# A change to a kernel

A Trainium2 kernel in raw Bass. Each change is traced through the code before it is run; then its result is given, and at the end why.

## The inputs

From the reference program:

~~~python
D_MODEL = 2048
BATCH = 1
SEQ = 256
DEPTH = 1
A_HEADS = 16
A_HEAD_DIM = 128
IDX_HEADS = 16
IDX_DIM = 64
INDEX_TOPK_MAX = 256
B_HEADS = 16
Q_LORA = 512
KV_LORA = 512
QK_NOPE = 128
QK_ROPE = 64
V_HEAD = 128
ROPE_THETA = 10000.0
D_FF = 5632
CONV_W = 3
PLE_DIM = 256
N_BRANCH = 2
Q_BLOCK = 128
DEEPNORM_ALPHA = (2.0 * DEPTH) ** 0.25
DEEPNORM_BETA = (8.0 * DEPTH) ** -0.25
LN_EPS = 1e-5
RMS_EPS = 1e-6
NEG = -1e30
SPLITS = (
    A_HEADS * A_HEAD_DIM,
    A_HEAD_DIM,
    A_HEAD_DIM,
    IDX_HEADS * IDX_DIM,
    IDX_DIM,
    IDX_HEADS,
    Q_LORA,
    KV_LORA,
    QK_ROPE,
    N_BRANCH * D_MODEL,
)
D_IN = sum(SPLITS)
kernel_name = "hybrid_dsa_mla_convffn_deepnorm_block"
_drawn_inputs = setup_inputs
def setup_inputs(seed: int = 0) -> dict:
    key = jax.random.key(seed)
    ks = jax.random.split(key, 24)
    f32 = jnp.float32
    nrm = lambda k, shape, fan_in, gain=1.0: jax.random.normal(k, shape, f32) * (gain * fan_in ** -0.5)
    L = DEPTH
    return {
        'x': jax.random.normal(ks[0], (BATCH, SEQ, D_MODEL), f32),
        'p': jax.random.normal(ks[1], (DEPTH, BATCH, SEQ, PLE_DIM), f32),
        'w_in': nrm(ks[2], (L, D_MODEL, D_IN), D_MODEL),
        'q_a_norm': 1.0 + 0.02 * jax.random.normal(ks[3], (L, Q_LORA), f32),
        'kv_a_norm': 1.0 + 0.02 * jax.random.normal(ks[4], (L, KV_LORA), f32),
        'w_uq': nrm(ks[5], (L, Q_LORA, B_HEADS, QK_NOPE + QK_ROPE), Q_LORA),
        'w_uk': nrm(ks[6], (L, KV_LORA, B_HEADS, QK_NOPE), KV_LORA),
        'w_uv': nrm(ks[7], (L, KV_LORA, B_HEADS, V_HEAD), KV_LORA),
        'w_branch_a': nrm(ks[8], (L, A_HEADS * A_HEAD_DIM, D_MODEL), A_HEADS * A_HEAD_DIM),
        'w_branch_b': nrm(ks[9], (L, B_HEADS * V_HEAD, D_MODEL), B_HEADS * V_HEAD),
        'w_o': nrm(ks[10], (L, D_MODEL, D_MODEL), D_MODEL, DEEPNORM_BETA),
        'ln1_g': 1.0 + 0.02 * jax.random.normal(ks[11], (L, D_MODEL), f32),
        'ln1_b': 0.02 * jax.random.normal(ks[12], (L, D_MODEL), f32),
        'w_up': nrm(ks[13], (L, D_MODEL, 2 * D_FF), D_MODEL),
        'conv_w': nrm(ks[14], (L, CONV_W, 2 * D_FF), CONV_W),
        'conv_b': 0.02 * jax.random.normal(ks[15], (L, 2 * D_FF), f32),
        'w_down': nrm(ks[16], (L, D_FF, D_MODEL), D_FF, DEEPNORM_BETA),
        'w_pg': nrm(ks[17], (L, D_MODEL, D_MODEL), D_MODEL),
        'b_pg': 0.02 * jax.random.normal(ks[18], (L, D_MODEL), f32),
        'w_pe': nrm(ks[19], (L, PLE_DIM, D_MODEL), PLE_DIM),
        'ln2_g': 1.0 + 0.02 * jax.random.normal(ks[20], (L, D_MODEL), f32),
        'ln2_b': 0.02 * jax.random.normal(ks[21], (L, D_MODEL), f32),
    }
def setup_inputs(seed=0):
    import zlib
    import numpy as np
    out = dict(_drawn_inputs(seed))
    spreads = {}
    factors = {'q_a_norm': 8.0,
     'kv_a_norm': 8.0,
     'ln1_g': 3.007,
     'ln1_b': 2.985,
     'conv_b': 7.559,
     'b_pg': 64.0,
     'ln2_g': 8.28,
     'ln2_b': 7.958}
    for name, (base, spread) in spreads.items():
        noise = np.random.default_rng([zlib.crc32(name.encode()), seed]).standard_normal(out[name].shape)
        drawn = base * np.exp(spread * noise) if base else spread * noise
        out[name] = __import__('jax').numpy.asarray(drawn.astype(out[name].dtype))
    for name, factor in factors.items():
        out[name] = (out[name] * factor).astype(out[name].dtype)
    return out
~~~

## The kernel

This version passes the check below. Parts that the changes do not touch are left out, as marked.

~~~python
from contextlib import ExitStack
import numpy as np
import concourse.bass as bass
from concourse import mybir
F32 = mybir.dt.float32
F32R = mybir.dt.float32r
ALU = mybir.AluOpType
ACT = mybir.ActivationFunctionType
AX_X = mybir.AxisListType.X
P = 128
S = 256
D = 2048
HEADS = 16
HD = 128
ROPE = 64
LORA = 512
TOPK = 64
FF = 5632
PLE = 256
ALPHA = 2.0 ** 0.25
LN_EPS = 1e-5
RMS_EPS = 1e-6
NEG = -1e30
SCALE_A = HD ** -0.5
SCALE_B = (HD + ROPE) ** -0.5
RING = 4
TURNS = (2, 3)
AHEAD = 3
BLK = 8
UNIT = BLK * P
DT = D // P
FT = FF // P
LT = LORA // P
N_FEAT = 20
T_KIDX, T_WIDX, T_KA, T_VA, T_QIDX, T_CQ, T_CKV = 0, 1, 2, 3, 4, 12, 16
SC = P + S
BLOCKS = ((0, 0, P), (1, P, S))
U_FEAT, U_QA, U_UQ, U_UK, U_UV = 2 * N_FEAT, 2 * DT, 12, 8, 8
U_GATE, U_BRANCH, U_O, U_PLE, U_PG, U_UP = 4 * DT, 4 * DT, 2 * DT, 4, 2 * DT, 4 * FT
U_DOWN_TILE = -(-FT // BLK)
DOWN_LAST = FT - (U_DOWN_TILE - 1) * BLK
U_BEFORE_DOWN = U_FEAT + U_QA + U_UQ + U_UK + U_UV + U_GATE + U_BRANCH + U_O + U_PLE + U_PG + U_UP
U_ALL = U_BEFORE_DOWN + U_DOWN_TILE * DT
C_CONV = 0
C_SLOPE = C_CONV + 8 * FT
C_LN1G = C_SLOPE + HEADS
C_LN1B = C_LN1G + DT
C_LN2G = C_LN1B + DT
C_LN2B = C_LN2G + DT
C_BPG = C_LN2B + DT
C_QN = C_BPG + DT
C_KVN = C_QN + LT
C_EPS = C_KVN + LT
N_PAR = C_EPS + 3
K_IDENT, K_MEAN = 0, P
K_STAY = 2 * P
K_COS, K_SIN, K_ROT, K_DUP, K_DUPROT = 0, S, 2 * S, 2 * S + P, 2 * S + 2 * P
K_EARLY = 2 * S + 3 * P
FIRST_LOADS = (("x", 0), ("w", 0), ("x", 1), ("x", 2), ("w", 1), ("x", 3), ("w", 2), ("w", AHEAD))
GRAN = 2
NG = DT // GRAN
LN_DVE, LN_POOL = range(0, 4), range(4, NG)
class Count:
    def __init__(self, start=0):
        self.base, self.k = start, 0
    @property
    def value(self):
        return self.base + self.k
    def add(self, n=1):
        self.k += n
def repeat(eng, times, body, *counts):
    starts = [c.value for c, _ in counts]
    with eng.Fori(0, times) as i:
        for (c, n), s in zip(counts, starts):
            c.base, c.k = i * n + s, 0
        body(i)
        assert all(c.k == n for c, n in counts), [(c.k, n) for c, n in counts]
    for (c, n), s in zip(counts, starts):
        c.base, c.k = s + times * n, 0
def hybrid_block(nc, stream, x_t, p_t, params, consts_stay, consts_early, masks, out):
    with ExitStack() as ctx:
        def sb(name, shape, dt=F32):
            return ctx.enter_context(nc.sbuf_tensor(name, shape, dt))
        def overlay(*items):
            with ExitStack() as phase:
                return [phase.enter_context(nc.sbuf_tensor(n, s, d)) for n, s, d in items]
        def gap(name, kib):
            return (name, [P, kib * 256], F32)
# ... lines 89 to 124 left out
        res, _, ple = overlay(("res", [P, DT, S], F32), gap("g5", 95), ("ple", [P, DT, S], F32))
# ... lines 126 to 130 left out
        bank = [ctx.enter_context(nc.psum_tensor(f"bank{i}", [P, 2 * S], F32)) for i in range(8)]
        def sem(name):
            return ctx.enter_context(nc.semaphore(name))
# ... lines 134 to 157 left out
        res_tile, sq_done, ln_mm, ln_msq, ln_mean, ln_var, ln_std, ln_rstd = (sem(n) for n in (
            "res_tile", "sq_done", "ln_mm", "ln_msq", "ln_mean", "ln_var", "ln_std", "ln_rstd"))
        ln_scaled, ln_pool, out_dve, out_act = (sem(n) for n in ("ln_scaled", "ln_pool", "out_dve", "out_act"))
        x1_hi, x1_lo, x1_kept = (sem(n) for n in ("x1_hi", "x1_lo", "x1_kept"))
        ple_read = sem("ple_read")
# ... lines 163 to 165 left out
        dve_step = sem("dve_step")
        out_done = sem("out_done")
        def chunk(g):
            return res[:, GRAN * g:GRAN * g + GRAN]
        def over_tiles(v):
            return v[:].rearrange("p (o s) -> p o s", o=1).to_broadcast([P, GRAN, S])
        def ple_bank(s, k):
            return bank[2 + (2 * s + k) % 6]
        block = ctx.enter_context(nc.Block())
        @block.sync
        def _(sp):
# ... lines 177 to 181 left out
            def load_four(i):
                for s in range(RING):
                    sp.wait_ge(lo_done, i * RING + (s - RING + 1))
                    sp.dma_start(raw[:, s], stream[i * RING + s]).then_inc(loaded[s], 16)
# ... lines 186 to 201 left out
            for n in range(NG):
                g = n // 2 + n % 2 * len(LN_DVE)
                if g in LN_DVE:
                    sp.wait_ge(out_dve, GRAN * (g + 1))
                else:
# ... lines 207 to 211 left out
        def _(pe):
            U, T = Count(), Count()
            pe.sem_inc(mm_done, 1)
            pe.sem_inc(idx_mm, 1)
            pe.sem_inc(sc_b, 1)
            pe.sem_inc(pv_mm, 1)
            def block_mm(s, c, b, x, first, last):
                w = slice(c * P, c * P + P)
                pe.matmul(bank[b][:], w_hi[:, s, w], x, start=first, stop=False)
                return pe.matmul(bank[b][:, S:2 * S], w_lo[:, s, w], x[:, 0:S], start=False, stop=last)
            def take_unit():
                pe.wait_ge(lo_done, U.value + 1)
            def take_bank(users=2, ahead=0):
                pe.wait_ge(bank_free, T.value + (3 - users + ahead))
            def unit_of_tile(s, b, x, k0, n=BLK, first=False, last=False, need=None, ahead=0):
                take_unit()
                if first:
                    take_bank(ahead=ahead)
                for c in range(n):
                    if need:
                        need(k0 + c)
                    ins = block_mm(s, c, b, x[:, k0 + c], first and c == 0, last and c == n - 1)
                ins.then_inc(mm_done, 1)
                U.add()
                if last:
                    T.add()
            def two_tiles(xs, before=None, needs=(None, None)):
                def body(i):
                    for s in range(4):
                        if before and s % 2 == 0:
                            before(i)
                        unit_of_tile(s, s // 2, xs[s // 2], BLK * (s % 2), first=s % 2 == 0,
                                     last=s % 2 == 1, need=needs[s // 2])
                return body
            def by_turns(xs, needs):
                def body(i):
                    for s in range(4):
                        unit_of_tile(s, s % 2, xs[s % 2], BLK * (s // 2), first=s < 2, last=s >= 2,
                                     need=needs[s % 2], ahead=s % 2)
                return body
            def each(sem_, n):
                def need(k):
                    if k % n == 0:
                        pe.wait_ge(sem_, k // n + 1)
                return need
            def outputs(n):
                def need(k):
                    if k % 2 == 0 and n == 1 and k >= BLK:
                        pe.wait_ge(o_lo_pool, (k - BLK) // 2 + 1)
                    elif k % 2 == 0:
                        pe.wait_ge(o_lo, k // 2 + 1 + 4 * (k // BLK) + 4 * n)
                return need
            STD = ((U, 4), (T, 2))
            x2 = (x_hl, x_hl)
            def tiles_split(sem_, start=0):
                def need(k):
                    if DT - 4 <= k < DT:
                        pe.wait_ge(sem_, k + 1 + start)
                    elif k % 4 == 0:
                        pe.wait_ge(sem_, k + 4 + start)
                return need
            def tiles_of_unit(x, k0, nk, per, after=None):
                def body(i):
                    for s in range(4):
# ... lines 276 to 286 left out
                return body
            two_tiles(x2, needs=(each(x_lo, 4), None))(0)
            repeat(pe, N_FEAT // 2 - 1, two_tiles(x2), *STD)
            pe.wait_ge(kc_in, 16)
# ... lines 291 to 299 left out
            J = Count()
            def indexer(i):
                pe.wait_ge(qi_staged, J.value + 1)
                pe.wait_ge(relu_done, 2 * J.value + 2)
                for q, c0, nk in BLOCKS:
                    for b in range(2):
                        h = slice(ROPE * b, ROPE * b + ROPE)
                        key = feat[h, T_KIDX if b == 0 else T_WIDX]
                        ins = pe.matmul(bank[4 + b][:, c0:c0 + nk], qi_st[h, q * P:q * P + P],
                                        key[:, 0:nk], start=True, stop=True)
                ins.then_inc(idx_mm, 1)
                J.add()
# ... lines 312 to 323 left out
            J = Count()
            def rotate(i, s):
                pe.wait_ge(rot_done, J.value + 1)
                pe.matmul(bank[4 + s % 2][:, 0:S], ke[:, K_ROT:K_ROT + P],
                          qp[:, i * 4 + s], start=True, stop=True).then_inc(rot_mm, 1)
                J.add()
# ... lines 330 to 386 left out
            def norm_sums(w):
                for n in range(2):
                    pe.wait_ge(bank_free, T.value + 1 + n)
                    pe.wait_ge(row_added[n], (DT - 1) * (w + 1) + 2)
                    pe.matmul(bank[n][:, 0:S], mean_of, rows[:, n], start=True, stop=False)
                for n, (done, last) in enumerate(((res_tile, res[:, DT - 1]), (sq_done, sq[:, 1]))):
                    pe.wait_ge(done, DT * (w + 1))
                    pe.matmul(bank[n][:, 0:S], mean_of, last, start=False, stop=True).then_inc(ln_mm, 1)
            def embedding_unit(s):
                take_unit()
                for t in range(4):
                    o = ple_bank(s, t // 2)[:, t % 2 * S:t % 2 * S + S]
                    for k in range(2):
                        w = slice((t * 2 + k) * P, (t * 2 + k + 1) * P)
                        pe.matmul(o, w_hi[:, s, w], p_hl[:, k, 0:S], start=k == 0, stop=False)
                        pe.matmul(o, w_hi[:, s, w], p_hl[:, k, S:2 * S], start=False, stop=False)
                        ins = pe.matmul(o, w_lo[:, s, w], p_hl[:, k, 0:S], start=False, stop=k == 1)
                ins.then_inc(mm_done, 1)
                U.add()
            repeat(pe, DT // 2, by_turns((m_hl, m_hl), needs=(tiles_split(m_lo), None)), *STD)
            pe.wait_ge(p_lo, 1)
            embedding_unit(0)
# ... lines 409 to 412 left out
            embedding_unit(3)
            repeat(pe, DT // 2, by_turns((x1_hl, x1_hl), needs=(each(x1_lo, GRAN), None)), *STD)
            repeat(pe, FT, two_tiles((x1_hl, x1_hl)), *STD)
            def down(i):
                for s in range(2 * U_DOWN_TILE):
                    t, c = divmod(s, U_DOWN_TILE)
                    lastu = c == U_DOWN_TILE - 1
                    unit_of_tile(s % RING, t, act_hl, c * BLK, DOWN_LAST if lastu else BLK,
                                 first=c == 0, last=lastu, need=tiles_split(act_lo, 1) if t == 0 else None)
            repeat(pe, DT // 2, down, (U, 2 * U_DOWN_TILE), (T, 2))
            norm_sums(1)
        @block.scalar
        def _(act):
            U, T = Count(), Count()
            act.sem_inc(relu_done, 2)
            act.sem_inc(gate_th, 2)
            def split_hi(s, n=UNIT):
                v, turn = (s + AHEAD) % RING, (s + AHEAD) // RING
                act.wait_ge(loaded[v], (U.value - s) * (16 // RING) + 16 * (turn + 1))
                act.wait_ge(mm_done, U.value + 1)
                act.activation(w_hi[:, v, 0:n], raw[:, v, 0:n], ACT.Copy).then_inc(hi_done, 1)
            def read_half(b, scale=1.0):
                act.wait_ge(mm_done, U.value + 1)
                act.wait_ge(bank_free, T.value + 1)
                act.activation(half[:, b % 2], bank[b][:, 0:S], ACT.Copy, scale=scale).then_inc(half_done, 1)
                T.add()
            def two_tiles(scale=1.0, before=None, after=None, ends=(1, 3)):
                def body(i):
                    for s in range(4):
                        split_hi(s)
                        U.add()
                        if s % 2 and before:
                            before(i)
                        if s in ends:
                            read_half(ends.index(s), scale)
                            if after:
                                after(i, ends.index(s))
                return body
            def tiles_of_unit(per, after=None):
                def body(i):
                    for s in range(4):
                        split_hi(s)
                        U.add()
                        for t in range(per):
                            read_half((2 + s * per + t) % 4)
                        if after:
                            after(s)
                return body
            STD = ((U, 4), (T, 2))
# ... lines 462 to 473 left out
            J = Count()
            def indexer(i):
                act.wait_ge(idx_mm, J.value + 2)
                for b in range(2):
                    act.wait_ge(idx_used, 2 * J.value + 1 + b)
                    act.activation(rel[:, b], bank[4 + b][:, 0:SC], ACT.Relu).then_inc(relu_done, 1)
                J.add()
            repeat(act, 4, two_tiles(before=indexer), *STD, (J, 2))
            act.wait_ge(par_in, 16)
            for n in range(2):
                act.wait_ge(rms_mm, n + 1)
                k = SCALE_B ** 2 if n == 0 else 1.0
                e = C_EPS + (2 if n == 0 else 1)
                act.activation(c_std[:, n], bank[6 + n][:, 0:S], ACT.Sqrt, scale=D / (LORA * k),
                               bias=par[:, e:e + 1]).then_inc(rms_std, 1)
            for n, t in enumerate((T_CQ, T_CKV)):
# ... lines 490 to 493 left out
            R = Count()
            def read_rotation(s):
                act.wait_ge(rot_mm, R.value + 1)
                act.wait_ge(rot_done, R.value + 1)
                act.activation(tmp[:, s % 2], bank[4 + s % 2][:, 0:S], ACT.Copy).then_inc(rot_read, 1)
                R.add()
            repeat(act, U_UQ // 4, tiles_of_unit(2), (U, 4), (T, 8))
            repeat(act, U_UK // 4, tiles_of_unit(2, after=read_rotation), (U, 4), (T, 8), (R, 4))
            def values(i):
                for s in range(4):
                    split_hi(s)
                    U.add()
                    act.wait_ge(mm_done, U.value + 1)
                    act.activation(v_mla[:, :, bass.ds(i * (4 * S) + s * S, S)],
                                   bank[s % 2][:].rearrange("p (b n) -> p b n", b=2), ACT.Copy
                                   ).then_inc(bank_free, 1)
                    T.add()
# ... lines 511 to 513 left out
            def heads(i):
                for par_ in range(2):
# ... lines 516 to 529 left out
                    act.wait_ge(bank_free, T.value + 2)
                    act.activation(gate[:, i * 4 + 2 * par_], tmp[:, 0], ACT.Tanh, scale=0.5).then_inc(gate_th, 1)
                    split_hi(3)
                    U.add()
# ... lines 534 to 537 left out
                    act.wait_ge(bank_free, T.value + 2)
                    act.activation(gate[:, i * 4 + 2 * par_ + 1], tmp[:, 1], ACT.Tanh, scale=0.5
                                   ).then_inc(gate_th, 1)
                    Hd.add()
# ... lines 542 to 554 left out
            N, A = Count(), Count()
            def squares(i, b):
                act.wait_ge(res_tile, N.value + 1)
                act.wait_ge(row_added[1], A.value + 1)
                A.add()
                act.activation(sq[:, b], res[:, i * 2 + b], ACT.Square).then_inc(sq_done, 1)
                N.add()
            def bring_sqrt_table():
                act.activation(eps_std[:], par[:, C_EPS:C_EPS + 1], ACT.Sqrt)
            def norm(w):
                act.wait_ge(ln_mean, w + 1)
                act.activation(var[:], mean[:], ACT.Square).then_inc(ln_msq, 1)
                act.wait_ge(ln_var, w + 1)
                act.activation(rstd[:], rstd[:], ACT.Sqrt, bias=par[:, C_EPS:C_EPS + 1]).then_inc(ln_std, 1)
# ... lines 569 to 572 left out
            def next_unit(s):
                split_hi(s)
                U.add()
            def keep_embedding(s):
                act.wait_ge(mm_done, first_ple + s + 2)
                for k in range(2):
                    act.activation(ple[:, 4 * s + 2 * k:4 * s + 2 * k + 2],
                                   ple_bank(s, k)[:].rearrange("p (t s) -> p t s", t=2), ACT.Copy
                                   ).then_inc(ple_read, 1)
            def x1_high(g):
                if g in LN_DVE:
                    act.wait_ge(ln_scaled, g + 1)
                    for t in range(GRAN * g, GRAN * g + GRAN):
                        act.activation(x1_hl[:, t, 0:S], res[:, t], ACT.Identity,
                                       bias=par[:, C_LN1B + t:C_LN1B + t + 1]).then_inc(x1_hi, 1)
                else:
                    act.wait_ge(ln_pool, g - LN_POOL[0] + 1)
                    t = slice(GRAN * g, GRAN * g + GRAN)
                    act.activation(x1_hl[:, t, 0:S], res[:, t], ACT.Copy).then_inc(x1_hi, GRAN)
# ... lines 592 to 607 left out
            G = Count()
            def pg_sigmoid(i, b):
                if b == 0:
                    return
                for b in range(2):
                    act.wait_ge(bank_free, T.value + 1 + b)
                    act.activation(tmp[:, b], tmp[:, b], ACT.Tanh, scale=0.5,
                                   bias=par[:, bass.ds(i * 2 + (C_BPG + b), 1)]).then_inc(pg_th, 1)
                for b in range(2):
                    act.wait_ge(pg_th, G.value + 1)
                    act.activation(tmp[:, b], tmp[:, b], ACT.Copy, scale=0.5, bias=0.5).then_inc(pg_sig, 1)
                    G.add()
            repeat(act, DT // 2, two_tiles(after=pg_sigmoid, ends=TURNS), *STD, (G, 2))
            J = Count()
            def silu_tanh(i, b):
                if b == 1:
                    act.wait_ge(cv_done, 2 * J.value + 1)
                    act.wait_ge(cv_free, J.value + 1)
                    act.activation(th[:], cv[:, 0], ACT.Tanh, scale=0.5).then_inc(th_done, 1)
                    act.wait_ge(th_done, J.value + 1)
                    act.activation(sig[:], th[:], ACT.Copy, bias=0.5, scale=0.5).then_inc(sig_done, 1)
                    J.add()
            repeat(act, FT, two_tiles(after=silu_tanh), *STD, (J, 1))
            def down(final):
                def body(i):
                    n_s = 2 * U_DOWN_TILE
                    for s in range(n_s):
                        if not (final and s + AHEAD >= n_s):
                            split_hi_down(s)
                        U.add()
                        if s % U_DOWN_TILE == U_DOWN_TILE - 1:
                            read_half(s // U_DOWN_TILE)
                            squares(i, s // U_DOWN_TILE)
                return body
            def split_hi_down(s):
                n = DOWN_LAST if (s + AHEAD) % U_DOWN_TILE == U_DOWN_TILE - 1 else BLK
                v, turn = (s + AHEAD) % RING, (s + AHEAD) // RING
                act.wait_ge(loaded[v], (U.value - s) * (16 // RING) + 16 * (turn + 1))
                act.wait_ge(mm_done, U.value + 1)
                act.activation(w_hi[:, v, 0:n * P], raw[:, v, 0:n * P], ACT.Copy).then_inc(hi_done, 1)
# ... lines 648 to 651 left out
            for g in LN_POOL:
                act.wait_ge(ln_pool, len(LN_POOL) + g - LN_POOL[0] + 1)
                for t in range(GRAN * g, GRAN * g + GRAN):
                    act.activation(res[:, t], res[:, t], ACT.Identity, scale=par[:, C_LN2G + t:C_LN2G + t + 1],
                                   bias=par[:, C_LN2B + t:C_LN2B + t + 1]).then_inc(out_act, 1)
        @block.vector
        def _(dve):
            U, T, H, V = Count(), Count(), Count(), Count()
            dve.sem_inc(bank_free, 2)
            dve.sem_inc(idx_used, 2)
            dve.sem_inc(rot_done, 2)
            dve.sem_inc(o_out, 2)
            def step(ins):
                ins.then_inc(dve_step, 1)
                V.add()
            def steps_done():
                dve.wait_ge(dve_step, V.value)
            def sub(o, a, b):
                return dve.tensor_tensor(o, a, b, ALU.subtract)
            def stt(o, a, s, b, op0, op1):
                return dve.scalar_tensor_tensor(out=o, in0=a, scalar=s, in1=b, op0=op0, op1=op1)
            def f32(ap):
                return ap.bitcast(F32)
            def split_lo(s, n=UNIT):
                v = (s + AHEAD) % RING
                dve.wait_ge(hi_done, U.value + (AHEAD + 1))
                sub(w_lo[:, v, 0:n], raw[:, v, 0:n], f32(w_hi[:, v, 0:n])).then_inc(lo_done, 1)
            def add_half(b, o, scale=1.0):
                dve.wait_ge(half_done, H.value + 1)
                stt(o, bank[b][:, S:2 * S], scale, half[:, b % 2], ALU.mult, ALU.add).then_inc(bank_free, 1)
                H.add()
                T.add()
            def tile_done():
                dve.wait_ge(bank_free, T.value + 2)
            def two_tiles(take, ends=(1, 3)):
                def body(i):
                    for s in range(4):
                        split_lo(s)
                        U.add()
                        if s in ends:
                            take(i, ends.index(s))
                return body
            STD = ((U, 4), (T, 2), (H, 2))
# ... lines 695 to 711 left out
            dve.wait_ge(bank_free, 2 + 4)
            step(dve.tensor_scalar(ka_s[:], feat[:, T_KA], SCALE_A, None, ALU.mult))
            steps_done()
            dve.sem_inc(pre_read, 1)
            step(dve.tensor_tensor(kpe[:], kpe[:], tmp[:, 0], ALU.add))
            steps_done()
            dve.sem_inc(pre_read, 1)
            J = Count()
            def q_and_indexer(i, b):
                add_half(b, qa[:, i * 2 + b])
                for e in range(2):
                    dve.wait_ge(relu_done, 2 * J.value + 3 + e)
                    dve.wait_ge(idx_used, 2 * J.value + 2 + e)
                    for q, c0, nk in BLOCKS:
                        ins = stt(score[:, c0:c0 + nk], rel[:, e, c0:c0 + nk],
                                  wix[:, q, bass.ds(i * 4 + (2 * b + e), 1)],
                                  score[:, c0:c0 + nk], ALU.mult, ALU.add)
                    ins.then_inc(idx_used, 1)
                J.add()
            repeat(dve, 4, two_tiles(q_and_indexer), *STD, (J, 2))
            dve.wait_ge(par_in, 16)
            def latent_norm(n):
                t = (T_CQ, T_CKV)[n]
                dve.wait_ge(rms_std, n + 1)
                step(dve.reciprocal(c_std[:, n], c_std[:, n]))
                steps_done()
                for k in range(LT):
                    g = (C_QN, C_KVN)[n] + k
                    stt(feat[:, t + k], feat[:, t + k], par[:, g:g + 1], c_std[:, n], ALU.mult, ALU.mult
                        ).then_inc(rms_n, 1)
            def latent_split(n):
                t, k = (T_CQ, T_CKV)[n], slice(LT * n, LT * n + LT)
                dve.wait_ge(rms_hi, n + 1)
                sub(c_hl[:, k, S:2 * S], feat[:, t:t + LT], f32(c_hl[:, k, 0:S])).then_inc(rms_lo, 1)
            latent_norm(0)
            step(dve.tensor_scalar(par[:, C_BPG:C_BPG + DT], par[:, C_BPG:C_BPG + DT], 0.5, None, ALU.mult))
            dve.wait_ge(caus_in, 16)
            dve.wait_ge(idx_used, 2 + HEADS)
            step(dve.tensor_tensor(score[:], score[:], caus[:], ALU.add))
            steps_done()
            step(dve.tensor_copy(work[:], score[:]))
            def topk_round():
                for q, c0, nk in BLOCKS:
                    steps_done()
                    dve.memset(spare[:], 0.0)
                    step(dve.max(top8[:, q], work[:, c0:c0 + nk]))
                    steps_done()
                    dve.memset(spare[:], 0.0)
                    step(dve.match_replace(out=work[:, c0:c0 + nk], in_to_replace=top8[:, q],
                                           in_values=work[:, c0:c0 + nk], imm_value=-3e38))
            def q_and_topk(first):
                def take(i, b):
                    add_half(b, qa[:, i * 2 + (DT // 2 + 2 * first + b)])
                    topk_round()
                return take
            two_tiles(q_and_topk(0))(0)
            latent_norm(1)
            two_tiles(q_and_topk(1))(0)
            latent_split(0)
            two_tiles(q_and_topk(2))(0)
            latent_split(1)
            two_tiles(q_and_topk(3))(0)
            gt, eq = rel[:, 0], rel[:, 1]
            def select(part):
                steps_done()
                if part == 0:
                    for q, c0, nk in BLOCKS:
                        c = slice(c0, c0 + nk)
                        step(dve.tensor_scalar(gt[:, c], score[:, c], top8[:, q, 7:8], None, ALU.is_gt))
                        step(dve.tensor_scalar(eq[:, c], score[:, c], top8[:, q, 7:8], None, ALU.is_equal))
                elif part == 1:
                    for q, c0, nk in BLOCKS:
                        c = slice(c0, c0 + nk)
                        step(dve.tensor_reduce(cnt[:, q:q + 1], gt[:, c], AX_X, ALU.add))
                        step(dve.tensor_tensor_scan(work[:, c], eq[:, c], eq[:, c], 0.0, ALU.add, ALU.max))
                elif part == 2:
                    step(dve.tensor_scalar(cnt[:], cnt[:], -1.0, float(TOPK), ALU.mult, ALU.add))
                    steps_done()
                    for q, c0, nk in BLOCKS:
                        c = slice(c0, c0 + nk)
                        step(stt(work[:, c], work[:, c], cnt[:, q:q + 1], eq[:, c], ALU.is_le, ALU.mult))
                else:
                    step(dve.tensor_tensor(work[:], work[:], gt, ALU.add))
                    steps_done()
                    step(dve.tensor_scalar(work[:], work[:], -1.0, -NEG, ALU.add, ALU.mult))
                    steps_done()
                    step(dve.tensor_tensor(madd[:], work[:], caus[:], ALU.add))
            R = Count()
            def rope_sum(j, b):
                dve.wait_ge(rot_mul, 2 * R.value + 2)
                dve.tensor_tensor(qp[:, j], qp[:, j], tmp[:, b], ALU.add).then_inc(rot_done, 1)
                R.add()
            def latent_tiles(base, rope, between=None):
                def body(i):
                    for s in range(4):
                        split_lo(s)
                        U.add()
                        if rope and s:
                            rope_sum(i * 4 + (s - 1), (s - 1) % 2)
                        for t in range(2):
                            add_half((2 * s + t + 2) % 4, qk[:, i * 8 + (base + 2 * s + t)])
                        if between:
                            between(s)
                    if rope:
                        rope_sum(i * 4 + 3, 1)
                return body
            latent_tiles(0, False, select)(0)
            steps_done()
            repeat(dve, U_UQ // 4 - 1, latent_tiles(8, False), (U, 4), (T, 8), (H, 8))
            repeat(dve, U_UK // 4, latent_tiles(24, True), (U, 4), (T, 8), (H, 8), (R, 4))
            def values(i):
                for s in range(4):
                    split_lo(s)
                    U.add()
                    T.add()
            repeat(dve, U_UV // 4, values, (U, 4), (T, 4))
            Hd = Count()
            dve.wait_ge(dist_in, 16)
            def gate_tile(b):
                dve.wait_ge(gate_th, G.value + 1)
                add_half(b, tmp[:, b])
                G.add()
            G = Count()
            def heads(i):
                for par_ in range(2):
                    h = Hd.value
                    split_lo(0)
                    U.add()
                    step(stt(bias[:], dist[:], par[:, bass.ds(i * 2 + (C_SLOPE + par_), 1)], madd[:],
                             ALU.mult, ALU.add))
                    steps_done()
                    dve.wait_ge(sc_a, h + 1)
                    step(dve.tensor_tensor(prob[:, 0], bank[2][:, 0:SC], bias[:], ALU.add))
                    dve.wait_ge(sc_b, h + 2)
                    step(dve.tensor_tensor(prob[:, 1], bank[3][:, 0:SC], caus[:], ALU.add))
                    steps_done()
                    for q, c0, nk in BLOCKS:
                        dve.tensor_reduce(nmx[:, :, q], prob[:, :, c0:c0 + nk], AX_X, ALU.max, negate=True
                                          ).then_inc(nmx_ready, 1)
                    split_lo(1)
                    U.add()
                    dve.wait_ge(exp_done, 4 * h + 4)
                    step(dve.reciprocal(rsm[:], sm[:]))
                    steps_done()
                    for m in range(2):
                        for q, c0, nk in BLOCKS:
                            c = 2 * m + q
                            dve.tensor_scalar(prob[:, m, c0:c0 + nk], prob[:, m, c0:c0 + nk],
                                              rsm[:, c:c + 1], None, ALU.mult).then_inc(prob_ready, 1)
                    gate_tile(0)
                    split_lo(2)
                    U.add()
                    dve.wait_ge(tr_mm, h + 1)
                    dve.wait_ge(pv_mm, h + 1)
                    dve.tensor_copy(prob_t[:, 1], bank[5][:, 0:SC]).then_inc(pt_b, 1)
                    split_lo(3)
                    U.add()
                    gate_tile(1)
                    dve.wait_ge(pv_mm, h + 2)
                    step(dve.tensor_scalar(qa[:, i * 2 + par_], bank[6 + par_][:, 0:S], 1.0, None, ALU.mult))
                    steps_done()
                    dve.tensor_scalar(qn[:, i * 2 + par_], bank[6 + par_][:, S:2 * S], 1.0, None, ALU.mult
                                      ).then_inc(o_out, 1)
                    Hd.add()
            repeat(dve, HEADS // 2, heads, (U, 8), (T, 4), (H, 4), (Hd, 2), (G, 4), (V, 10))
            n = 0
            dve.wait_ge(o_out, HEADS + 2)
            for src, dst, k0 in branch_inputs[0:3]:
                for k in range(k0, k0 + BLK, 2):
                    n += 1
                    dve.wait_ge(o_hi, n)
                    sub(dst[:, k:k + 2, S:2 * S], src[:, k:k + 2], f32(dst[:, k:k + 2, 0:S])).then_inc(o_lo, 1)
            dve.wait_ge(gate_th, 2 + 2 * DT)
            def split_tile(hl, j, v, done):
                step(dve.tensor_scalar(hl[:, j, 0:S], v, 1.0, None, ALU.mult))
                steps_done()
                sub(hl[:, j, S:2 * S], v, f32(hl[:, j, 0:S])).then_inc(done, 1)
            def gated(i, b):
                add_half(b, tmp[:, b], 0.5)
                tile_done()
                step(stt(tmp[:, b], gate[:, i * 2 + b], 1.0, tmp[:, b], ALU.add, ALU.mult))
                if b:
                    steps_done()
                    step(dve.tensor_tensor(merged[:], tmp[:, 0], tmp[:, 1], ALU.add))
                    steps_done()
                    split_tile(m_hl, i, merged[:], m_lo)
            repeat(dve, DT, two_tiles(gated, TURNS), *STD, (V, 4))
            dve.wait_ge(m_lo, DT)
            def norm(w):
                dve.wait_ge(ln_mm, 2 * w + 1)
                dve.tensor_copy(mean[:], bank[0][:, 0:S]).then_inc(ln_mean, 1)
                dve.wait_ge(ln_msq, w + 1)
                dve.wait_ge(ln_mm, 2 * w + 2)
                step(dve.tensor_tensor(var[:], bank[1][:, 0:S], var[:], ALU.subtract))
                steps_done()
                dve.tensor_scalar(rstd[:], var[:], 0.0, None, ALU.max).then_inc(ln_var, 1)
                dve.wait_ge(ln_mean, w + 1)
                centre(0)
                dve.wait_ge(ln_std, w + 1)
                step(dve.reciprocal(rstd[:], rstd[:]))
                steps_done()
                dve.sem_inc(ln_rstd, 1)
                for g in LN_DVE[1:]:
                    centre(g)
            def centre(g):
                step(sub(chunk(g), chunk(g), over_tiles(mean)))
            def scale(g, c_g):
                for t in range(GRAN * g, GRAN * g + GRAN):
                    step(stt(res[:, t], res[:, t], par[:, c_g + t:c_g + t + 1], rstd[:], ALU.mult, ALU.mult))
                steps_done()
            def x1_split(g):
                dve.wait_ge(x1_hi, GRAN * (g + 1))
                if g in LN_DVE:
                    for t in range(GRAN * g, GRAN * g + GRAN):
                        ins = stt(x1_hl[:, t, S:2 * S], res[:, t], par[:, C_LN1B + t:C_LN1B + t + 1],
                                  f32(x1_hl[:, t, 0:S]), ALU.add, ALU.subtract)
                else:
                    t = slice(GRAN * g, GRAN * g + GRAN)
                    ins = sub(x1_hl[:, t, S:2 * S], res[:, t], f32(x1_hl[:, t, 0:S]))
                ins.then_inc(x1_lo, 1)
            def next_unit(s):
                split_lo(s)
                U.add()
            def residual(i, b):
                add_half(b, tmp[:, b])
                tile_done()
                dve.wait_ge(res_in, 16)
                stt(res[:, i * 2 + b], res[:, i * 2 + b], ALPHA, tmp[:, b], ALU.mult, ALU.add).then_inc(res_tile, 1)
            repeat(dve, DT // 2, two_tiles(residual, TURNS), *STD)
            first_ple = U.value
            norm(0)
            for g in range(NG):
                if g in LN_DVE:
                    scale(g, C_LN1G)
                    dve.sem_inc(ln_scaled, 1)
                if g in (0, 2, 3, 4):
                    next_unit(U.value - first_ple)
                if g:
                    x1_split(g - 1)
            x1_split(NG - 1)
            dve.wait_ge(ple_read, 8)
            dve.wait_ge(x1_kept, 1)
            G = Count()
            def embed(i, b):
                add_half(b, tmp[:, b])
                if b == 0:
                    return
                for b in range(2):
                    t = i * 2 + b
                    dve.wait_ge(pg_sig, G.value + 1)
                    G.add()
                    step(dve.tensor_tensor(tmp[:, b], tmp[:, b], ple[:, t], ALU.mult))
                for b in range(2):
                    t = i * 2 + b
                    steps_done()
                    step(stt(res[:, t], res[:, t], ALPHA, tmp[:, b], ALU.mult, ALU.add))
            repeat(dve, DT // 2, two_tiles(embed, TURNS), *STD, (G, 2), (V, 4))
            steps_done()
            J = Count()
            step(dve.memset(u[:, :, 0:2], 0.0))
            steps_done()
            def conv(i, b):
                w = [par[:, bass.ds(i * 8 + (C_CONV + 4 * b + k), 1)] for k in range(4)]
                add_half(b, u[:, b, 2:S + 2])
                tile_done()
                dve.wait_ge(cv_free, J.value + 1)
                step(dve.tensor_scalar(cv[:, b], u[:, b, 2:S + 2], w[2], w[3], ALU.mult, ALU.add))
                steps_done()
                step(stt(cv[:, b], u[:, b, 1:S + 1], w[1], cv[:, b], ALU.mult, ALU.add))
                steps_done()
                stt(cv[:, b], u[:, b, 0:S], w[0], cv[:, b], ALU.mult, ALU.add).then_inc(cv_done, 1)
                if b == 1:
                    J.add()
            repeat(dve, FT, two_tiles(conv), *STD, (J, 1), (V, 4))
            def down(final):
                def body(i):
                    n_s = 2 * U_DOWN_TILE
                    for s in range(n_s):
                        if not (final and s + AHEAD >= n_s):
                            last = (s + AHEAD) % U_DOWN_TILE == U_DOWN_TILE - 1
                            split_lo(s, (DOWN_LAST if last else BLK) * P)
                        U.add()
                        if s % U_DOWN_TILE == U_DOWN_TILE - 1:
                            b = s // U_DOWN_TILE
                            t = i * 2 + b
                            add_half(b, tmp[:, b])
                            tile_done()
                            dve.tensor_tensor(res[:, t], res[:, t], tmp[:, b], ALU.add).then_inc(res_tile, 1)
                return body
            repeat(dve, DT // 2 - 1, down(False), (U, 2 * U_DOWN_TILE), (T, 2), (H, 2))
            down(True)(DT // 2 - 1)
            norm(1)
            for g in LN_DVE:
                scale(g, C_LN2G)
                for t in range(GRAN * g, GRAN * g + GRAN):
                    dve.tensor_scalar(res[:, t], res[:, t], par[:, C_LN2B + t:C_LN2B + t + 1], None, ALU.add
                                      ).then_inc(out_dve, 1)
        @block.gpsimd
        def _(pool):
            pool.sem_inc(row_added[0], 2)
            pool.sem_inc(row_added[1], 2)
            pool.wait_ge(bank_free, 2 + 12)
            with pool.Fori(0, HEADS // 2) as j:
                pool.wait_ge(idx_mm, j + 1)
                pool.tensor_copy(qi_st[:], feat[:, j + T_QIDX]).then_inc(qi_staged, 1)
            V, R = Count(), Count()
            pool.wait_ge(ke_in, 16)
            def step(ins):
                ins.then_inc(pool_step, 1)
                V.add()
            def steps_done():
                pool.wait_ge(pool_step, V.value)
            def rope(i):
                for s in range(4):
                    j = i * 4 + s
                    pool.wait_ge(rot_read, R.value + 1)
                    pool.tensor_tensor(tmp[:, s % 2], tmp[:, s % 2], ke[:, K_SIN:K_SIN + S], ALU.mult
                                       ).then_inc(rot_mul, 1)
                    pool.tensor_tensor(qp[:, j], qp[:, j], ke[:, K_COS:K_COS + S], ALU.mult
                                       ).then_inc(rot_mul, 1)
                    R.add()
            repeat(pool, U_UK // 4, rope, (R, 4))
            pool.wait_ge(rot_done, 2 + 8)
            pool.wait_ge(bank_free, 2 + N_FEAT + DT + 40)
            with pool.Fori(0, HEADS // 2) as i:
                for par_ in range(2):
                    pool.wait_ge(sc_b, i * 2 + (par_ + 1))
                    if par_ == 0:
                        pool.tensor_copy(qp_st[:], qp[:, i])
                    pool.tensor_copy(qa_st[:], qa[:, i * 2 + par_])
                    pool.tensor_copy(qn_st[:], qn[:, i * 2 + par_]).then_inc(q_staged, 1)
                    pool.wait_ge(pv_mm, i * 2 + (par_ + 1))
                    pool.wait_ge(bank_free, 2 + N_FEAT + DT + 40 + U_UV)
                    pool.tensor_copy(v_st[:], v_mla[:, :, bass.ds(i * (2 * HD) + par_ * HD, HD)]
                                     ).then_inc(v_staged, 1)
            for n, k in enumerate(range(BLK, DT, 2)):
                pool.wait_ge(o_hi, 3 * (BLK // 2) + n + 1)
                pool.tensor_tensor(ob_hl[:, k:k + 2, S:2 * S], qn[:, k:k + 2], ob_hl[:, k:k + 2, 0:S].bitcast(F32),
                                   ALU.subtract).then_inc(o_lo_pool, 1)
            pool.wait_ge(p_hi, 1)
            pool.tensor_tensor(p_hl[:, :, S:2 * S], p_raw[:], p_hl[:, :, 0:S].bitcast(F32), ALU.subtract
                               ).then_inc(p_lo, 1)
            A = Count()
            def add_row(w, t, b):
                for n, (done, new) in enumerate(((res_tile, res[:, t]), (sq_done, sq[:, b]))):
                    pool.wait_ge(row_added[n], A.value + 2)
                    pool.wait_ge(done, A.value + 1 + w)
                    pool.tensor_tensor(rows[:, n], rows[:, n], new, ALU.add).then_inc(row_added[n], 1)
                A.add()
            def add_rows(w):
                def body(i):
                    for b in range(2):
                        add_row(w, i * 2 + b, b)
                repeat(pool, DT // 2 - 1, body, (A, 2))
                add_row(w, DT - 2, 0)
            def clear_rows():
                step(pool.memset(rows[:], 0.0))
                steps_done()
            def norm(w):
                pool.wait_ge(sq_done, DT * (w + 1))
                pool.wait_ge(ln_mean, w + 1)
                for c in LN_POOL:
                    step(pool.tensor_tensor(chunk(c), chunk(c), over_tiles(mean), ALU.subtract))
                steps_done()
                pool.wait_ge(ln_rstd, w + 1)
                for g in LN_POOL:
                    ins = pool.tensor_tensor(chunk(g), chunk(g), over_tiles(rstd), ALU.mult)
                    if w == 0:
                        step(ins)
                        steps_done()
                        for t in range(GRAN * g, GRAN * g + GRAN):
                            ins = pool.tensor_scalar(res[:, t], res[:, t], par[:, C_LN1G + t:C_LN1G + t + 1],
                                                     par[:, C_LN1B + t:C_LN1B + t + 1], ALU.mult, ALU.add)
                    ins.then_inc(ln_pool, 1)
            pool.wait_ge(m_lo, DT)
            clear_rows()
            add_rows(0)
            norm(0)
            for g in LN_DVE:
                pool.wait_ge(x1_lo, g + 1)
                for t in range(GRAN * g, GRAN * g + GRAN):
                    step(pool.tensor_scalar(res[:, t], res[:, t], 1.0, par[:, C_LN1B + t:C_LN1B + t + 1],
                                            ALU.mult, ALU.add))
            steps_done()
            pool.sem_inc(x1_kept, 1)
            J = Count()
            pool.sem_inc(cv_free, 1)
            pool.sem_inc(act_lo, 1)
            def activate(j):
                pool.wait_ge(act_lo, J.value + 1)
                pool.wait_ge(sig_done, J.value + 1)
                step(pool.tensor_tensor(av[:], sig[:], cv[:, 0], ALU.mult))
                pool.wait_ge(cv_done, 2 * J.value + 2)
                steps_done()
                step(pool.tensor_tensor(av[:], av[:], cv[:, 1], ALU.mult))
                steps_done()
                pool.sem_inc(cv_free, 1)
                step(pool.tensor_copy(act_hl[:, j, 0:S], av[:]))
                steps_done()
                pool.tensor_tensor(act_hl[:, j, S:2 * S], av[:], act_hl[:, j, 0:S].bitcast(F32), ALU.subtract
                                   ).then_inc(act_lo, 1)
                J.add()
            repeat(pool, FT, activate, (J, 1), (V, 3))
            clear_rows()
            add_rows(1)
            norm(1)
def feature_tiles(w_in):
    at = np.cumsum([0, HEADS * HD, HD, HD, HEADS * ROPE, ROPE, HEADS, LORA, LORA, ROPE, 2 * D])
    q_a, k_a, v_a, q_idx, k_idx, w_idx, c_q, c_kv, k_pe, gates = (
        w_in[:, a:b] for a, b in zip(at[:-1], at[1:]))
    pad = np.zeros((D, ROPE - HEADS), w_in.dtype)
    first = np.concatenate([k_idx, k_pe, w_idx, pad, k_idx, k_a, v_a, q_idx, c_q, c_kv], axis=1)
    return first, q_a, gates
def units_two_per_tile(w):
    n = w.shape[1] // P
    return w.reshape(2, BLK, P, n, P).transpose(3, 0, 2, 1, 4).reshape(2 * n, P, UNIT)
def units_by_turns(w):
    u = units_two_per_tile(w)
    return u.reshape(-1, 2, 2, P, UNIT).transpose(0, 2, 1, 3, 4).reshape(u.shape)
def units_of_tiles(w, per):
    k, n = w.shape[0] // P, w.shape[1] // P
    return w.reshape(k, P, n // per, per, P).transpose(2, 1, 3, 0, 4).reshape(n // per, P, UNIT)
def in_pairs(a, b):
    k = a.shape[0]
    return np.stack([a.reshape(k, -1, P), b.reshape(k, -1, P)], axis=2).reshape(k, -1)
def by_tile(v):
    return v.reshape(-1, P).T
def feature_major(a):
    return np.ascontiguousarray(a.T.reshape(-1, P, S).transpose(1, 0, 2))
def constants():
    t = np.arange(S)
    diff = t[:, None] - t[None, :]
    sc = np.concatenate([diff[0:P, 0:P], diff[P:S, 0:S]], axis=1)
    masks = np.stack([np.where(sc >= 0, 0.0, NEG), sc]).astype(np.float32)
    inv = np.float32(10000.0) ** (-np.arange(0, ROPE, 2, dtype=np.float32) / np.float32(ROPE))
    ang = inv[:, None] * t.astype(np.float32)[None, :]
    cos, sin = (np.tile(f(ang).astype(np.float32), (4, 1)) for f in (np.cos, np.sin))
    rot = np.zeros((P, P), np.float32)
# ... lines 1150 to 1163 left out
def kernel(**inputs):
# ... lines 1165 to 1182 left out
    assert stream.shape[0] == U_ALL
    conv = np.concatenate([w["conv_w"], w["conv_b"][None]])
    conv = conv.reshape(4, 2, FT, P).transpose(3, 2, 1, 0).reshape(P, -1)
    slopes = np.tile(-np.exp2(-8.0 * np.arange(1, HEADS + 1) / HEADS).astype(np.float32), (P, 1))
    eps = np.tile(np.array([LN_EPS, RMS_EPS, RMS_EPS / SCALE_B ** 2], np.float32), (P, 1))
# ... lines 1188 to 1196 left out
    args = [nc.dram_tensor(k, v.shape, F32, kind="ExternalInput").ap() for k, v in arrays.items()]
    args.append(nc.dram_tensor("out", (P, DT, S), F32, kind="ExternalOutput").ap())
# ... lines 1199 to 1203 left out
~~~

## The check

Each version is built for the chip and then run in the instruction-level simulator with its race detector on. The run must end, and the outputs must be finite and agree with the reference within bounds. A version can fail by a data race, a semaphore race, a deadlock, NaN or inf, wrong values, a read of memory that it has not written, or a refusal by the build. The simulator fills memory that was never written with NaN and refuses most reads of bytes that still belong to an earlier tile.

## Change 1, to the kernel above

~~~diff
--- before.py
+++ after.py
@@ -911,14 +911,16 @@
                 step(dve.reciprocal(rstd[:], rstd[:]))
                 steps_done()
                 dve.sem_inc(ln_rstd, 1)
-                for g in LN_DVE[1:]:
-                    centre(g)
             def centre(g):
                 step(sub(chunk(g), chunk(g), over_tiles(mean)))
-            def scale(g, c_g):
+            def scale(g, c_g, done=None):
                 for t in range(GRAN * g, GRAN * g + GRAN):
                     step(stt(res[:, t], res[:, t], par[:, c_g + t:c_g + t + 1], rstd[:], ALU.mult, ALU.mult))
                 steps_done()
+                if done:
+                    dve.sem_inc(done, 1)
+                if g + 1 in LN_DVE:
+                    centre(g + 1)
             def x1_split(g):
                 dve.wait_ge(x1_hi, GRAN * (g + 1))
                 if g in LN_DVE:
@@ -942,9 +944,8 @@
             norm(0)
             for g in range(NG):
                 if g in LN_DVE:
-                    scale(g, C_LN1G)
-                    dve.sem_inc(ln_scaled, 1)
-                if g in (0, 2, 3, 4):
+                    scale(g, C_LN1G, ln_scaled)
+                if g in (1, 2, 3, 4):
                     next_unit(U.value - first_ple)
                 if g:
                     x1_split(g - 1)
~~~

### Trace

1. Hunks in order.
 a. `norm(w)` on the vector queue loses `for g in LN_DVE[1:]: centre(g)`. This touches chunks 1 to 3 of `res` (tiles 2 to 7), `mean` and `dve_step`.
 b. `scale(g, c_g, done=None)` gains, after its `steps_done()`, an optional `dve.sem_inc(done, 1)` and then `centre(g + 1)` for g = 0, 1, 2. Same buffers, plus `ln_scaled`.
 c. The caller passes `ln_scaled` into `scale`. The vector's `next_unit` positions go from (0, 2, 3, 4) to (1, 2, 3, 4), touching `w_lo`, `raw`, `w_hi`, `hi_done`, `lo_done`. The second-norm caller `scale(g, C_LN2G)` is textually unchanged but now also runs `centre(g + 1)`.

2. Is every chunk still centred exactly once? `LN_DVE = range(0, 4)`. `norm` runs `centre(0)`, and `scale(0)`, `scale(1)`, `scale(2)` run `centre(1)`, `centre(2)`, `centre(3)`. In `scale(3)`, 4 is not in `LN_DVE`. Chunks 4 to 7 are centred by Pool in `for c in LN_POOL`. The arithmetic in program order is complete and unduplicated, for both w = 0 and w = 1.

3. Does the count of `dve_step` stay right? Per norm the old code made 1 step (var), 1 (`centre(0)`), 1 (reciprocal), 3 (centres) and 8 (scales). The new one makes the same 14 in another order. All are outside `repeat`, so no `(V, 4)` trip count changes. `steps_done()` waits for `V.value` at its own place, so each wait covers exactly the steps already issued there. Nothing here hangs.

4. Is chunk 0 centred when `scale(0)` reads it? `centre(0)` is followed by `dve.wait_ge(ln_std, w + 1)`, `step(dve.reciprocal(rstd[:], rstd[:]))` and `steps_done()`. With v steps before `centre(0)`, the wait is for v + 2, which includes both the centre and the reciprocal. The two multiplies of `scale(0)` therefore read finished data. Closed by that `steps_done()`.

5. Is chunk 1 centred when `scale(1)` reads it? Let V be v2 after the reciprocal's wait. For w = 0 the vector queue now holds:
 - stt on `res[:, 0]`, step v2 + 1
 - stt on `res[:, 1]`, step v2 + 2
 - wait `dve_step` >= v2 + 2
 - `sem_inc(ln_scaled, 1)`
 - `centre(1)`, writes `res[:, 2:4]`, step v2 + 3
 - g = 0 is not in (1, 2, 3, 4), so no `next_unit`; `if g:` is false, so no `x1_split`
 - g = 1: `step(stt(res[:, t], res[:, t], par[...], rstd[:], ALU.mult, ALU.mult))` with t = 2.
 That last instruction reads and rewrites `res[:, 2]`, half of what the instruction directly before it writes. `scale` opens with the loop and has no wait before it. The last wait on the queue asked for v2 + 2, and the centre is v2 + 3.

6. Can queue order excuse that pair? The Trainium skill's VectorE page says that the DRAIN does not make a same-engine read-after-write safe, and reports a following op reading the tail of a just-written tile stale with no semaphore between. That measurement used a plain copy and `[P,1]` operands. It also says one intervening op removed the stale read; here there is none between `centre(1)` and the stt on tile 2. The pair is a read after write, and a write after write, on `res[:, 2]` with no semaphore. The stt on `res[:, 3]` also precedes any wait covering v2 + 3; the next is the `steps_done()` at the end of `scale(1)`, waiting for v2 + 5.

7. What did the old order rely on? All three centres were issued before `scale(0)`, whose closing `steps_done()` waited on them before `scale(1)` began. The new placement puts the centre just after that wait, so the cover is gone.

8. Middle and last trips, w = 0. After `centre(2)` come `next_unit`, with `dve.wait_ge(hi_done, ...)`, and `x1_split(0)`, with `dve.wait_ge(x1_hi, 2)`. ScalarE's `x1_hi` follows `ln_scaled` >= 1, signalled before `centre(2)` was issued. `hi_done` comes from ScalarE's weight conversion. Neither carries the completion of `centre(2)` to `scale(2)`. There are intervening vector ops here, which lessens a stale read in practice, yet no wait names the step. `centre(3)` before `scale(3)` has the same shape. For w = 1, `centre(g + 1)` is followed by two `tensor_scalar` adds on chunk g that increment `out_dve`, then `scale(g + 1)`, again with no wait on `dve_step`.

9. Is the `ln_scaled` signal to ScalarE early? It sits after `steps_done()` in `scale`, so the multiplies of chunk g are complete. `x1_high(g)` reads chunk g while `centre(g + 1)` writes chunk g + 1, which is disjoint. `x1_split(g)` also reads chunk g only. Sound.

10. Does the moved `next_unit` starve anyone? Its argument `U.value - first_ple` still runs 0, 1, 2, 3. The first one now comes after `scale(1)`, which waits only on the vector's own steps, and still before `x1_split(0)`, the first wait on `x1_hi`. `embedding_unit(3)` needs that unit's `lo_done`, and no ScalarE increment made after that unit is required to reach it. ScalarE's own sequence in lines 592 to 607 is left out, but the printed vector code puts no new cross-engine wait ahead of the split except its `hi_done`. No cycle is visible.

11. Is `mean` still intact for the later centres? In the printed code its writer is `dve.tensor_copy(mean[:], bank[0][:, 0:S])`, once per norm, on this same queue, ahead of all centres, with `ln_mean` waited on. The overlay placing of `mean` is not in the printed lines; Pool's `over_tiles(mean)` reads in the same phase. Nothing decided here rests on it.

12. Weighing. Coverage, step counts, the handoff to ScalarE and the moved unit split all hold. The fault is `centre(1)` followed at once by the multiply of `res[:, 2]`, with the preceding wait stopping one step short. It is present on every schedule, since both are adjacent on one queue, and it is met in the first norm, before the output exists. Stale data would also give wrong values, but the unordered access is met first. The forecast is a data race on `res` between two vector instructions.

Verdict before the run: it fails with a data race (chance of passing: 4 in 100).

### Result

The version failed with a data race.

~~~text
RaceCondition: Single-core race (core 0)
READ(res) without proper synchronization with prior op WRITE(res) which is DVE instruction #889, but this READ is only synchronized with DVE instructions through #888.
Prior Instruction I-4424 : DVE TensorTensor out=[dt.float32@res_set+512:[[4096, 128], [1, 512]]] in=[dt.float32@res_set+512:[[4096, 128], [1, 512]], dt.float32@mean_set:[[256, 128], [0, 2], [1, 256]]] op=AluOpType.subtract  update:S[dve_step]++1
Current Instruction I-4425 : DVE TensorScalarPtr out=[dt.float32@res_set+512:[[4096, 128], [1, 256]]] in=[dt.float32@res_set+512:[[4096, 128], [1, 256]], dt.float32@par_set+370:[[459, 128], [1, 1]], dt.float32@rstd_set:[[256, 128], [1, 256]]] op0=AluOpType.mult reverse0=False op1=AluOpType.mult reverse1=False apply_transpose=False is_tensor_scalar_addr=False is_scalar_tensor_tensor=True is_tensor_tensor_scan=False negate_second_output=False  update:S[dve_step]++1
~~~

## Trying a fix

Step 5 found this: instruction #889, the write at `res_set+512`, is `centre(1)`, and I-4425 is the multiply of `res[:, 2]`, synchronized only through #888. Step 8 gives the uncovered later pairs. A `steps_done()` opening `scale` covers every chunk in both norms.

~~~diff
--- before.py
+++ after.py
@@ -915,4 +915,5 @@
                 step(sub(chunk(g), chunk(g), over_tiles(mean)))
             def scale(g, c_g, done=None):
+                steps_done()
                 for t in range(GRAN * g, GRAN * g + GRAN):
                     step(stt(res[:, t], res[:, t], par[:, c_g + t:c_g + t + 1], rstd[:], ALU.mult, ALU.mult))
~~~

The new wait asks for `V.value` after `centre(g)`, so both multiplies of chunk g follow that write, in both norms. It adds no increment, and each awaited step is already issued on the same queue, so counts hold and it cannot deadlock. The later centres and the moved `next_unit` stay. What remains is an ordering in the left-out ScalarE lines or an overlaid buffer that the first race hid; neither looks likely. Chance of passing: 91 in 100.

The patched version passed the check.

The run confirms that the added wait orders each centre before its multiplies in the simulator; the patched version was not run on a chip. It cures the fault and keeps the later centres and the moved `next_unit`. The wait at the head of `scale(0)` is redundant, since `norm` has already waited for those steps. No run tested the `next_unit` hunk alone.

## Why change 1 failed

A vector instruction's output is ordered before the next reader on the same queue by a wait on its increment or on something ordered after it, or by an explicit drain. Before the change all centres were issued ahead of `scale(0)`, and its closing `steps_done()` covered them before `scale(1)`.

The Trainium skill's VectorE page says the DRAIN does not make a same-engine read-after-write safe. Its tensor measurement found the writer's last ≈32 bf16 columns stale, while here the next instruction reads the first half of the written range. Harm on a chip is therefore unclear.

The trace in hindsight. The verdict and its forecast were right; steps 5 and 7 decided it and hold. Step 10 partly rested on left-out ScalarE lines, and step 11 left the placing of `mean` open; neither bears on the verdict. The first run settled the pair on `res[:, 2]` only. Step 8's further pairs, `centre(2)` and `centre(3)` and those of the second norm, were not named by the message; the patched version has a wait for each of them at the head of `scale`. Its pass also shows that the moved `next_unit` brings no deadlock in the simulator.

To carry over. To carry over, when a vector instruction is moved behind a `steps_done()` that used to cover it, find the next reader of its output on the same queue and check that an explicit drain or a wait between the two, the wait on the moved step's own count or on something ordered after that step, covers it, since the checker does not accept queue order for it.
